# A change to a kernel

A Trainium2 kernel in raw Bass. Each change is traced through the code before it is run; then its result is given, and at the end why.

## The inputs

From the reference program:

~~~python
D_MODEL = 1024
BATCH = 1
SEQ = 256
DEPTH = 1
D_MIX = D_MODEL
D_ATT = D_MIX // 2
ATT_HEAD_DIM = 64
ATT_HEADS = D_ATT // ATT_HEAD_DIM
D_MLSTM = D_MIX - D_ATT
MLSTM_HEADS = 4
MLSTM_HEAD_DIM = D_MLSTM // MLSTM_HEADS
IN_WIDTH = 3 * D_ATT + 4 * D_MLSTM + 2 * MLSTM_HEADS
MOBA_BLOCK = 256
MOBA_TOPK = 3
MOBA_Q_CHUNK = 32
ROPE_THETA = 10000.0
MLSTM_CHUNK = 128
CONV_WIDTH = 4
N_GROUPS = 4
EXPERTS_PER_GROUP = 8
N_EXPERTS = N_GROUPS * EXPERTS_PER_GROUP
TOP_K_EXPERTS = 2
D_EXPERT = 512
MOE_BLOCK_ROWS = 256
NORM_EPS = 1e-6
NEG_INF = -1e30
DEPTH_2 = 2
N_MEM = 256
EPS = 1e-6
SEQ_WIDTH = 2 * D_MODEL
XA_HEADS = 4
XA_HEAD_DIM = D_MODEL // XA_HEADS
XA_WIDTH = XA_HEADS * XA_HEAD_DIM
MIX_WIDTH = SEQ_WIDTH + XA_WIDTH
GLA_HEADS = 4
GLA_DK = (D_MODEL // 2) // GLA_HEADS
GLA_DV = SEQ_WIDTH // GLA_HEADS
GLA_RANK = 16
GLA_TAU = 16.0
GLA_CHUNK = 64
S5_GROUP = 16
S5_GROUPS = SEQ_WIDTH // S5_GROUP
S5_STATE = 64
S5_CHUNK = 128
S5_DT_MIN = 1e-3
S5_DT_MAX = 1e-1
def setup_inputs(seed=0):
    out = dict(first_inputs(seed))
    for name, value in second_inputs(seed + 1).items():
        if name != "x":
            out[name + "_2"] = value
    return out
def setup_inputs(seed=0):
    import zlib
    import numpy as np
    out = dict(_drawn_inputs(seed))
    spreads = {}
    factors = {'norm1_g': 5.428,
     'conv_b': 8.0,
     'attn_out_g': 7.101,
     'mlstm_out_g': 8.0,
     'norm2_g': 3.912,
     'b_rg': 8.0,
     'b_re': 7.808,
     'norm_w_2': 3.109,
     'mem_norm_w_2': 8.0,
     'gla_gate_bias_2': 2.916,
     'gla_out_norm_w_2': 6.811,
     's5_lam_re_2': 200.0,
     's5_b_glu_2': 64.0,
     'final_norm_w_2': 22.489,
     's5_lam_im_2': 25.304,
     's5_log_step_2': 27.68,
     's5_b_re_2': 35.664,
     's5_b_im_2': 35.544,
     's5_c_re_2': 35.08,
     's5_c_im_2': 35.136}
    for name, (base, spread) in spreads.items():
        noise = np.random.default_rng([zlib.crc32(name.encode()), seed]).standard_normal(out[name].shape)
        drawn = base * np.exp(spread * noise) if base else spread * noise
        out[name] = jnp.asarray(drawn.astype(out[name].dtype))
    for name, factor in factors.items():
        out[name] = (out[name] * factor).astype(out[name].dtype)
    return out
~~~

## The kernel

This version passes the check below. Parts that the changes do not touch are left out, as marked.

~~~python
from contextlib import ExitStack
import numpy as np
import concourse.bass as bass
from concourse import mybir
F32 = mybir.dt.float32
F32R = mybir.dt.float32r
BF16 = mybir.dt.bfloat16
I32 = mybir.dt.int32
U32 = mybir.dt.uint32
ALU = mybir.AluOpType
ACT = mybir.ActivationFunctionType
AX = mybir.AxisListType.X
# ... lines 13 to 20 left out
RING = 3
# ... lines 22 to 63 left out
class Core:
    def __init__(self, nc, ctx, dram):
        self.nc, self.ctx, self.dram = nc, ctx, dram
        self.ring = self.sb("ring", [P, RING, TILE])
# ... lines 68 to 76 left out
        self.ps = ctx.enter_context(nc.psum_tensor("ps", [P, 8, 512], F32))
        self.stage_sems = None
        self.landed = [self.sem(f"weights_landed_{j}") for j in range(RING)]
        self.tile_done = self.sem("tile_done")
# ... lines 81 to 108 left out
    def slot(self, n, k=8):
        return self.ring[:, n % RING, :].rearrange("p (k n) -> p k n", k=k)
    def wait_tile(self, pe, n):
        pe.wait_ge(self.landed[n % RING], 16 * (n // RING + 1))
# ... lines 113 to 117 left out
def stream(k, sp, used_from, used_to):
    n0, n1 = used_from + RING, min(used_to + RING, T_END)
    def load(n, j):
        sp.wait_ge(k.tile_done, n - (RING - 1))
        sp.dma_start(k.ring[:, j, :], k.dram["weights"][n]).then_inc(k.landed[j], 16)
    body = (n1 - n0) // RING
    if body > 1:
        with sp.Fori(0, body) as i:
            for j in range(RING):
                sp.wait_ge(k.tile_done, i * RING + (n0 + j - (RING - 1)))
                sp.dma_start(k.ring[:, (n0 + j) % RING, :],
                             k.dram["weights"][bass.ds(i * RING + (n0 + j), 1)].rearrange("a p n -> (a p) n")
                             ).then_inc(k.landed[(n0 + j) % RING], 16)
        n0 += body * RING
    for n in range(n0, n1):
        load(n, n % RING)
# ... lines 134 to 162 left out
class TwoBanks:
# ... lines 164 to 179 left out
    def done(self, p):
        return self.piece_done if self.tile(p) is None else self.k.tile_done
    def full(self, p):
        if self.tile(p) is not None:
            return self.k.tile_done, self.tile(p) + 1
        return self.piece_done, sum(self.tile(q) is None for q, _o in self.pieces[:self.at[p] + 1])
# ... lines 186 to 189 left out
    w, bank = k.slot(n), banks.bank(p)
# ... lines 191 to 205 left out
    w, bank = k.slot(TILE_OF[p]), banks.bank(p)
# ... lines 207 to 225 left out
def stage_mix(k, a):
    nc, d = k.nc, k.dram
    with ExitStack() as ctx:
# ... lines 229 to 245 left out
        t4 = r2[0:4, :].rearrange("p (i t) -> p i t", i=8)
# ... lines 247 to 254 left out
        logf, cum, b, pm, mt, tmp, one = (t4[:, i, :] for i in range(7))
# ... lines 256 to 259 left out
        names = ("small_in", "mix_const_in", "pos_in", "rows_in", "x_in", "mem_in", "w_gate_in", "cexp_ready", "crep_ready",
# ... lines 261 to 263 left out
                 "scored", "masked", "exp_done", "p_turned", "pT_ready", "pv_done", "conv_done", "conv_silu_done",
# ... lines 265 to 267 left out
        (small_in, mix_const_in, pos_in, rows_in, x_in, mem_in, wg_in, cexp_ready, crep_ready, x_summed,
         x_rstd_ready, x_scaled, x_turned, hT_ready, mem_summed, mem_rstd_ready, mem_scaled, mem_turned, memT_ready,
         angles_ready, tables_ready, f_ready, f_exp, q4_zeroed, m_ready, e_ready, quads_ready, rotated, qk_turned, qkT_ready,
         scored, masked, expd, p_turned, pT_ready, pv_done, conv_done, silu_done, a_bc, d_masked, d_exp, s_raw, s_ready,
# ... lines 272 to 281 left out
        with nc.Block() as block:
            @block.sync
            def _(sp):
                def tile(n):
                    if n >= RING:
                        sp.wait_ge(k.tile_done, n - (RING - 1))
                    sp.dma_start(k.ring[:, n % RING, :], d["weights"][n]).then_inc(k.landed[n % RING], 16)
                sp.dma_start(k.cols[:], d["cols"]).then_inc(small_in, 16)
                sp.dma_start(k.const[:], d["consts"]).then_inc(small_in, 16)
                for n in range(RING):
# ... lines 292 to 306 left out
            def _(pe):
# ... lines 308 to 344 left out
                def score(hp):
# ... lines 346 to 352 left out
                    last.then_inc(scored, 1)
# ... lines 354 to 438 left out
                def out_half(i):
                    pe.wait_ge(mixT_ready, i + 1)
                    for n in range(N_OUT):
                        k.wait_tile(pe, TILE_OF[f"O{n}"])
                        w = k.slot(TILE_OF[f"O{n}"])
                        for t in range(TT):
# ... lines 445 to 447 left out
                            if i:
                                last.then_inc(k.tile_done if t else o_part, 1)
# ... lines 450 to 557 left out
            def _(dve):
# ... lines 559 to 613 left out
                dve.tensor_tensor(logf, logf, tmp, ALU.subtract)
# ... lines 615 to 619 left out
                dve.tensor_tensor(b, ig, cum, ALU.subtract)
# ... lines 621 to 630 left out
                dve.tensor_tensor(sc[:, 2:3], total, sc[:, 0:1], ALU.subtract)
# ... lines 632 to 637 left out
                dve.tensor_tensor(one, tmp, mt, ALU.subtract)
                dve.tensor_tensor(a_rows[:], cum, mt, ALU.subtract)
# ... lines 640 to 653 left out
                for t in range(TT):
# ... lines 655 to 662 left out
                    dve.tensor_tensor(dst[:, :, 0, :], dst[:, :, 0, :], swp[:, :, 0, :], ALU.subtract)
# ... lines 664 to 667 left out
                def mask(hp):
                    dve.wait_ge(scored, hp + 1)
# ... lines 670 to 784 left out
                for n in range(N_OUT):
                    for t in range(TT):
                        if t == 0:
                            dve.wait_ge(o_part, n + 1)
                        else:
                            dve.wait_ge(k.tile_done, TILE_OF[f"O{n}"] + 1)
# ... lines 791 to 799 left out
def stage_route(k, a):
    with ExitStack() as ctx:
# ... lines 802 to 821 left out
        with k.nc.Block() as block:
            @block.sync
            def _(sp):
                def tile(n):
                    sp.wait_ge(k.tile_done, n - (RING - 1))
                    sp.dma_start(k.ring[:, n % RING, :], k.dram["weights"][n]).then_inc(k.landed[n % RING], 16)
# ... lines 828 to 832 left out
                for j in range(RING):
# ... lines 834 to 837 left out
                for n in range(T_END_FIRST - RING, T_END_FIRST):
                    sp.wait_ge(k.tile_done, n + 1)
                    load_expert(k, sp, a, 1, n % RING)
# ... lines 841 to 917 left out
            def _(dve):
# ... lines 919 to 935 left out
                for t in range(TT):
                    dve.max_index(gi[:, t, :], gm[:, t, :], g8[:, t, :])
                    dve.tensor_scalar(ge[:, t, :], a["logits"][:, t, 0:4], gm[:, t, 0:1], None, ALU.subtract)
# ... lines 939 to 960 left out
                dve.tensor_tensor(dl[:], et[:, :, 1], et[:, :, 0], ALU.subtract).then_inc(gap_ready, 1)
# ... lines 962 to 970 left out
                dve.tensor_tensor(rest[:], h_tm, a["h2"][:, :, 0, :], ALU.subtract).then_inc(rest_ready, 1)
# ... lines 972 to 990 left out
                dve.tensor_tensor(a["h2"][:, :, 2, :], rest[:], a["h2"][:, :, 1, :], ALU.subtract)
# ... lines 992 to 1005 left out
def stage_experts(k, a):
    S2, HALF = 2 * SLOTS, TILE // 2
    with ExitStack() as ctx:
# ... lines 1009 to 1017 left out
        landed, rings = a["expert_landed"], (a["ring2"], k.ring)
# ... lines 1019 to 1027 left out
        with k.nc.Block() as block:
            @block.sync
            def _(sp):
                n_pass = passes(sp)
                def load(b, step, tile):
                    for j in range(3):
                        sp.wait_ge(done, step * 3 + (j + 1 + DONE0))
                        for h in range(2):
                            at = slice(h * HALF, (h + 1) * HALF)
                            sp.dma_start(rings[b][:, j, at], tile(j)[:, at]).then_inc(landed[b][j][h], 16)
# ... lines 1038 to 1046 left out
                for n in range(T_END_FIRST, T_END_FIRST + RING):
                    sp.wait_ge(done, n_pass * (3 * N_EXP) + (n % RING + 1 - 3 + DONE0))
                    sp.dma_start(k.ring[:, n % RING, :], k.dram["weights"][n]).then_inc(k.landed[n % RING], 16)
            @block.tensor
            def _(pe):
# ... lines 1052 to 1072 left out
                with pe.Fori(0, n_pass) as p:
                    with pe.Fori(0, N_EXP // 2) as i:
                        for b in range(2):
# ... lines 1076 to 1079 left out
                            for j in range(2):
                                for h in range(2):
                                    pe.wait_ge(landed[b][j][h], n_landed)
# ... lines 1083 to 1103 left out
                            for h in range(2):
                                pe.wait_ge(landed[b][2][h], n_landed)
# ... lines 1106 to 1161 left out
def stage_first_end(k, a):
    with ExitStack() as ctx:
# ... lines 1164 to 1171 left out
        with k.nc.Block() as block:
# ... lines 1173 to 1194 left out
            def _(act):
# ... lines 1196 to 1199 left out
                for t in range(TT):
                    act.wait_ge(*((half_done, 1) if t == 0 else (k.tile_done, T_END_FIRST + 1)))
# ... lines 1202 to 1219 left out
            def _(pe):
# ... lines 1221 to 1235 left out
                memory_half(1, range(KD // 2, KD)).then_inc(k.tile_done, 1)
def first_block(k, a):
    with ExitStack() as ctx:
        rows = k.hold_rows(("b_g1", "b_g2"), ctx)
        a |= {
# ... lines 1241 to 1245 left out
            "expert_landed": [[[k.sem(f"expert_landed_{b}_{j}_{h}") for h in range(2)] for j in range(RING)] for b in range(2)],
            "gate_rows_in": rows,
        }
        with ExitStack() as mixing:
            k.mix_const = k.sb("mix_const", [P, N_MIX_CONST], ctx=mixing)
            stage_mix(k, a)
        a["ring2"] = k.sb("ring2", [P, RING, TILE], ctx=ctx)
        a["h2"] = k.sb("h2", [P, TT, 3, D], BF16, ctx=ctx)
        a["norm_f"] = k.sb("norm_f", [P, D], ctx=ctx)
        a |= {"y": k.sb("y", [P, 512], ctx=ctx), "selT": k.sb("selT", [P, 2, TOK], ctx=ctx)}
        stage_route(k, a)
        stage_experts(k, a)
        stage_first_end(k, a)
OUT_ORDER = {"gla": ((0, 0), (0, 1), (0, 2), (1, 2), (1, 0), (1, 1)), "s5": ((0, 2), (0, 0), (0, 1), (1, 2), (1, 0), (1, 1))}
class OutProjection:
    PLACE = {"p1": (0, 0), "p6": (0, 1), "p5": (1, 0), "p7": (1, 1), "p4": (2, 0), "p3": (3, 0), "p2": (3, 1)}
    PRODUCTS = ("p1", "p6", "p5", "p7", "p4", "p3", "p2")
    def __init__(self, k, name, first, zT, bases, row_sums, weight_sums, ctx, sq=None):
        self.k, self.first, self.zT, self.bases, self.order = k, first, zT, bases, OUT_ORDER[name]
        self.row_sums, self.weight_sums = row_sums, weight_sums
        self.rows_ready = [k.sem(f"{name}_out_rows_ready_{kb}") for kb in range(3)]
        self.weights_ready = k.sem(f"{name}_out_weights_ready")
        self.bank_done = k.sem(f"{name}_out_bank_done")
        self.added = k.sem(f"{name}_out_added")
        self.summed = k.sem(f"{name}_out_squared")
        self.sq = k.sb(f"{name}_out_sq", [P, 512], ctx=ctx) if sq is None else sq
        self.part = k.sb(f"{name}_out_part", [P, TOK], ctx=ctx)
        self.ss = k.sb(f"{name}_out_ss", [P, TT, 2], ctx=ctx)
        self.rstd = k.sb(f"{name}_out_rstd", [P, TT], ctx=ctx)
        self.rstd_ready = k.sem(f"{name}_out_rstd_ready")
    def rows_of(self, kb):
        return [self.zT[:, 8 * kb + 4 * j:8 * kb + 4 * j + 4, t * P:(t + 1) * P] for t in range(TT) for j in range(2)]
    def weights_of(self, i):
        w = self.k.slot(self.first + i)
        return [w[:, 4 * j:4 * j + 4, TOK * n:TOK * n + TOK] for j in range(2) for n in range(2)]
    def sum_of(self, n, p):
        b, h = self.PLACE[p]
        return self.k.ps[:, self.bases[n] + b, TOK * h:TOK * h + TOK]
    def ends(self, i):
        n = self.order[i][0]
        return all(m != n for m, _kb in self.order[i + 1:])
    def dve_rows(self, dve, kb):
        a11, a12, a21, a22 = self.rows_of(kb)
        s1, s2, s4 = self.row_sums[kb]
        dve.tensor_tensor(s1, a21, a22, ALU.add)
        dve.drain()
        dve.tensor_tensor(s2, s1, a11, ALU.subtract)
# ... lines 1293 to 1311 stand in the diff
        k.wait_tile(pe, self.first + i)
        pe.wait_ge(self.rows_ready[kb], 1)
        pe.wait_ge(self.weights_ready, i + 1)
        a11, a12, s3, a22 = self.rows_of(kb)
        b11, t3, b21, b22 = self.weights_of(i)
        s1, s2, s4 = self.row_sums[kb]
        t1, t2, t4 = self.weight_sums[i % 2]
        factors = {"p1": (a11, b11), "p2": (a12, b21), "p3": (s4, b22), "p4": (a22, t4), "p5": (s1, t1), "p6": (s2, t2),
                   "p7": (s3, t3)}
        for p in products:
            rows, w = factors[p]
            for kk in range(4):
                last = pe.matmul(self.sum_of(n, p), rows[:, kk, :], w[:, kk, :],
                                 start=(first and kk == 0 and self.PLACE[p][1] == 0), stop=(self.ends(i) and kk == 3),
                                 skip_group_check=True)
            if p == self.PRODUCTS[-1]:
                last.then_inc(k.tile_done, 1)
            elif self.ends(i) and p in ("p6", "p7", "p4"):
                last.then_inc(self.bank_done, 1)
    def dve_add(self, dve, n):
        x11, x12, x21, x22 = (self.k.x[:, t, n * 512 + TOK * h:n * 512 + TOK * h + TOK] for t in range(TT) for h in range(2))
        v, add = self.part[:], lambda x, y: dve.tensor_tensor(x, x, y, ALU.add)
        dve.wait_ge(self.bank_done, 3 * n + 1)
        dve.tensor_copy(v, self.sum_of(n, "p1"))
        dve.drain()
        add(x11, v)
        dve.drain()
        add(v, self.sum_of(n, "p6"))
        dve.drain()
        add(x12, v)
        add(x21, v)
        add(x22, v)
        dve.drain()
        dve.wait_ge(self.bank_done, 3 * n + 2)
        add(x21, self.sum_of(n, "p7"))
        add(x12, self.sum_of(n, "p5"))
        add(x22, self.sum_of(n, "p7"))
        dve.drain()
        add(x22, self.sum_of(n, "p5"))
        dve.wait_ge(self.bank_done, 3 * n + 3)
        add(x21, self.sum_of(n, "p4")).then_inc(self.added, 1)
        dve.wait_ge(self.k.tile_done, self.first + max(i for i in range(6) if self.order[i][0] == n) + 1)
        add(x12, self.sum_of(n, "p3"))
        add(x11, self.sum_of(n, "p2")).then_inc(self.added, 1)
# ... lines 1356 to 1368 left out
def stage_gla_layer(k, a):
    with ExitStack() as ctx:
# ... lines 1371 to 1384 left out
        lr, li, ls, th, red, redc, t1, t2, ar, ai = (sb(f"s5_{x}", [P, 64]) for x in (
            "lam_re", "lam_im", "log_step", "th", "red", "redc", "t1", "t2", "ar", "ai"))
# ... lines 1387 to 1401 left out
        (low_in, half_done, out_dve, out_act, r_done, rT_ready, g_pre, abs_ready, log_ready, g_ready, cum_done, exp_done,
         dec_ready, turned, qkT_ready, att_done, att_ready, upd_done, state_ready, tile_out, o_ready, o_copied, summed,
         rstd_ready, o_normed, o_turned, z_ready, scored, max_ready, xa_exp_done, p_ready, p_turned, pT_ready,
# ... lines 1405 to 1424 left out
        def wait_half(engine, i):
            engine.wait_ge(k.tile_done if i % 2 else half_done, T_GLA + i // 2 + 1 if i % 2 else i // 2 + 1)
# ... lines 1427 to 1430 left out
        with k.nc.Block() as block:
# ... lines 1432 to 1441 left out
            def _(pe):
                def half(i):
# ... lines 1444 to 1459 left out
                    last.then_inc(k.tile_done if h else half_done, 1)
# ... lines 1461 to 1507 left out
                    for t in range(TT):
                        last = pe.transpose(endT_ps[:, h, t, :], key[0:64, t, h * P:(h + 1) * P], k.c("ident")[0:64, 0:64])
                last.then_inc(turned, 1)
                half(8)
                pe.wait_ge(qkT_ready, 1)
                for h in range(4):
                    for t in range(TT):
                        s = slice(t * P, (t + 1) * P)
                        last = pe.matmul(k.ps[:, 4 + h // 2, 256 * (h % 2) + t * P:256 * (h % 2) + (t + 1) * P],
                                         kT[:, h, s], qT[:, h, s], start=True, stop=True)
                for h in range(4):
                    for t in range(TT):
                        last = pe.matmul(cross_ps[:, 2 * h + t, :], endT[:, h, t, :], qT[:, h, t * P + 64:(t + 1) * P],
                                         start=True, stop=True)
                last.then_inc(att_done, 1)
                for i in range(9, 12):
                    half(i)
                pe.wait_ge(att_ready, 1)
                pe.wait_ge(out_act, 12 - DVE_HALVES)
                for h in range(4):
                    update(0, h)
                half(12)
                pe.wait_ge(state_ready, 4)
                intra(0).then_inc(o_ready, 1)
                half(13)
                pe.wait_ge(tile_out, 1)
                intra(1)
                inter(1).then_inc(o_ready, 1)
                half(14)
                for i in range(15, 22):
                    half(i)
                for r in range(2):
                    pe.wait_ge(o_normed, 1)
                    if r:
                        pe.wait_ge(z_ready, 1)
                    turn(k, pe, v[:, :, r * 1024:(r + 1) * 1024], KD, fm(lo), o_turned)
                    half(22 + r)
                for i in range(24, HALVES):
                    half(i)
                pe.wait_ge(out_act, HALVES - DVE_HALVES)
                for h in range(4):
                    for t in range(TT):
                        for c in range(2):
# ... lines 1551 to 1556 stand in the diff
                    for m in range(2):
                        for t in range(TT):
                            last = pe.transpose(t_ps[:, h, m, t * P:(t + 1) * P], p[:, 2 * h + t, m * P:(m + 1) * P],
                                                k.c("ident"))
                last.then_inc(p_turned, 1)
                out.pe_tile(pe, 1, out.PRODUCTS[:4])
                pe.wait_ge(pT_ready, 1)
                for f in range(8):
                    for m in range(2):
                        last = pe.matmul(fm(hi)[:, f, :], vm[:, m, f * P:(f + 1) * P], pT[:, f // 2, m, :],
                                         start=(m == 0), stop=(m == 1))
                last.then_inc(xa_out, 1)
                out.pe_tile(pe, 1, out.PRODUCTS[4:])
                out.pe_tile(pe, 2)
                pe.wait_ge(z_ready, 3)
                out.pe_tile(pe, 3)
                out.pe_tile(pe, 4)
                pe.wait_ge(ab_ready, 1)
                pe.wait_ge(out.added, 2)
                pe.transpose(k.ps[:, 0, 0:P], ab[:].rearrange("p c n -> p (c n)"), k.c("ident")).then_inc(ab_turned, 1)
                out.pe_tile(pe, 5)
                pe.wait_ge(ab_copied, 1)
                for j, t in enumerate((1, 0)):
                    pe.wait_ge(s5_scaled, j + 1)
                    for f in range(KD):
                        last = pe.transpose(hT_ps[:, t, f // 4, f % 4], xn[:, t, f * P:(f + 1) * P], k.c("ident"))
                        if f % 4 == 3:
                            last.then_inc(s5_turned, 1)
            @block.scalar
            def _(act):
                def take(i):
                    wait_half(act, i)
                    act.activation(half_dst(i), half_bank(i), ACT.Silu if i in Z_HALVES else ACT.Copy).then_inc(out_act, 1)
                act.wait_ge(abs_ready, 1)
                act.activation(lg, lg, ACT.Exp, scale=-1.0)
                act.drain()
                act.activation(lg, lg, ACT.Ln, bias=1.0).then_inc(log_ready, 1)
                take(4)
                act.wait_ge(cum_done, 1)
                act.activation(eq[:], two(2), ACT.Exp)
                act.activation(ek[:], two(2), ACT.Exp, scale=-1.0)
                act.activation(lg, two(4), ACT.Exp)
                act.activation(decay[:], k.ps[:, 0, 0:16], ACT.Exp).then_inc(exp_done, 1)
                for i in range(5, 16):
                    take(i)
                act.wait_ge(o_copied, 1)
                for t in range(TT):
                    for h in range(4):
                        i = 4 * t + h
                        act.activation(junk[:], v[:, t, h * 512:(h + 1) * 512], ACT.Square,
                                       accum_out=ss[:, i:i + 1]).then_inc(summed, 1)
                        act.drain()
                for i in range(16, HALVES):
                    take(i)
                act.wait_ge(max_ready, 1)
                for i in range(8):
                    last = act.activation(p[:, i, :], s_ps[:, i, :], ACT.Exp, bias=mx[:, i:i + 1], scale=1.0 / 16.0,
                                          accum_out=rs[:, i:i + 1])
                last.then_inc(xa_exp_done, 1)
                act.wait_ge(lam_in, 48)
                act.activation(ls[:], ls[:], ACT.Exp).then_inc(dt_ready, 1)
                act.wait_ge(args_ready, 1)
                act.activation(a["decay"][:], a["decay"][:], ACT.Exp)
                act.activation(ai[:], red[:], ACT.Sin)
                act.activation(ar[:], redc[:], ACT.Sin).then_inc(trig_ready, 1)
                out.act_squares(act, 0)
                act.wait_ge(ab_turned, 1)
                act.activation(ab_T[:], k.ps[:, 0, 0:P], ACT.Copy).then_inc(ab_copied, 1)
                act.wait_ge(ab_copied, 1)
                act.dma_start(k.dram["s5_ab_rows"].rearrange("c n p -> (c n) p"), ab_T[:]).then_inc(ab_out, 16)
                out.act_squares(act, 1)
            @block.gpsimd
# ... lines 1629 to 1634 stand in the diff
                def take(i):
                    wait_half(dve, i)
                    dve.tensor_copy(half_dst(i), half_bank(i)).then_inc(out_dve, 1)
                dve.memset(a["half_pi"][:], float(np.pi / 2))
                take(0)
                dve.wait_ge(r_done, 1)
                dve.tensor_copy(rT[:], k.ps[0:16, 2, 0:TOK]).then_inc(rT_ready, 1)
                take(1)
                dve.wait_ge(g_pre, 1)
                dve.tensor_tensor(g, two(0), bc(k.row("gla_bias"), 1, TT), ALU.add)
                dve.drain()
                dve.scalar_tensor_tensor(out=lg, in0=g, scalar=-1.0, in1=g, op0=ALU.mult, op1=ALU.max).then_inc(abs_ready, 1)
                take(2)
                dve.wait_ge(log_ready, 1)
                dve.scalar_tensor_tensor(out=g, in0=g, scalar=0.0, in1=lg, op0=ALU.min, op1=ALU.subtract)
                dve.drain()
                dve.tensor_scalar(g, g, 1.0 / 16.0, None, ALU.mult).then_inc(g_ready, 1)
                take(3)
                dve.drain()
                dve.wait_ge(exp_done, 1)
                dve.scalar_tensor_tensor(out=q, in0=q, scalar=128 ** -0.5, in1=eq[:], op0=ALU.mult, op1=ALU.mult)
                dve.tensor_tensor(ek[:], key, ek[:], ALU.mult)
                dve.drain()
                dve.tensor_tensor(key, key, lg, ALU.mult).then_inc(dec_ready, 1)
                dve.memset(att, 0.0)
                dve.wait_ge(turned, 9)
                dve.tensor_copy(qT[:], fm(two(0)))
                dve.tensor_copy(endT[:], endT_ps)
                dve.tensor_copy(kT[:], fm(two(2))).then_inc(qkT_ready, 1)
                dve.drain()
                dve.wait_ge(att_done, 1)
                dve.copy_predicated(att, bc(k.c("chunk_tri"), 1, 8).bitcast(U32),
                                    k.ps[:, 4:6, :].rearrange("p b (i t) -> p (b i) t", i=4))
                for h in range(4):
                    dve.tensor_scalar(qT[:, h, 192:256], qT[:, h, 192:256], decay[:, 2 * (4 + h):2 * (4 + h) + 1], None, ALU.mult)
                dve.drain()
                dve.tensor_copy(att[0:64, :, 64:128], cross_ps).then_inc(att_ready, 1)
                for h in range(5):
                    if h < 4:
                        dve.wait_ge(upd_done, h + 1)
                        dve.tensor_scalar(state[:, h, :], state_ps(h)[:, 0, :], decay[:, 2 * h + 1:2 * h + 2], None, ALU.mult)
                    if h:
                        dve.tensor_tensor(state[:, h - 1, :], state[:, h - 1, :], state_ps(h - 1)[:, 1, :], ALU.add
                                          ).then_inc(state_ready, 1)
                    dve.drain()
                dve.wait_ge(o_ready, 1)
                dve.tensor_copy(v[:, 0, :].rearrange("p (h e) -> p h e", h=4), lo).then_inc(tile_out, 1)
                dve.wait_ge(o_ready, 2)
                dve.tensor_copy(v[:, 1, :].rearrange("p (h e) -> p h e", h=4), lo).then_inc(o_copied, 1)
                dve.wait_ge(rstd_ready, 1)
                for t in range(TT):
                    for h in range(4):
                        o = v[:, t, h * 512:(h + 1) * 512]
                        i = 4 * t + h
                        last = dve.scalar_tensor_tensor(out=o, in0=o, scalar=rstd[:, i:i + 1], in1=k.row("gla_out_g"),
                                                        op0=ALU.mult, op1=ALU.mult)
                last.then_inc(o_normed, 1)
                for r in range(2):
                    dve.wait_ge(o_turned, KD * (r + 1))
                    dve.wait_ge(out_act, 16 + 4 * r - DVE_HALVES)
                    z = zT[:, 8 * r:8 * r + 8, :]
# ... lines 1696 to 1703 stand in the diff
                dve.tensor_scalar(mx[:], mx[:], -1.0 / 16.0, None, ALU.mult).then_inc(max_ready, 1)
                dve.wait_ge(xa_exp_done, 1)
                dve.reciprocal(rs[:], rs[:])
                dve.drain()
                for i in range(8):
                    last = dve.tensor_scalar(p[:, i, :], p[:, i, :], rs[:, i:i + 1], None, ALU.mult)
# ... lines 1710 to 1722 stand in the diff
                dve.drain()
                range_reduce(dve, red[:], t1[:], th[:])
                dve.drain()
                dve.tensor_scalar(a["turns"][:], red[:], 1.0 / TWO_PI, None, ALU.mult)
                quarter_turn(dve, redc[:], t1[:], red[:]).then_inc(args_ready, 1)
                dve.wait_ge(trig_ready, 1)
                dve.tensor_tensor(ab[:, 0, :], ar[:], a["decay"][:], ALU.mult)
                dve.tensor_tensor(ab[:, 1, :], ai[:], a["decay"][:], ALU.mult)
                dve.tensor_tensor(t1[:], lr[:], lr[:], ALU.mult)
                dve.tensor_tensor(t2[:], li[:], li[:], ALU.mult)
                dve.drain()
                dve.sem_inc(ab_ready, 1)
                dve.tensor_tensor(a["decay"][:], a["decay"][:], a["decay"][:], ALU.mult)
                dve.tensor_scalar(ar[:], ab[:, 0, :], -1.0, None, ALU.add)
                dve.tensor_tensor(t1[:], t1[:], t2[:], ALU.add)
                dve.drain()
                dve.reciprocal(t1[:], t1[:])
                dve.tensor_tensor(th[:], ar[:], lr[:], ALU.mult)
                dve.tensor_tensor(red[:], ab[:, 1, :], li[:], ALU.mult)
                dve.tensor_tensor(redc[:], ab[:, 1, :], lr[:], ALU.mult)
                dve.tensor_tensor(t2[:], ar[:], li[:], ALU.mult)
                dve.drain()
                dve.tensor_tensor(th[:], th[:], red[:], ALU.add)
                dve.tensor_tensor(redc[:], redc[:], t2[:], ALU.subtract)
                dve.drain()
                pairs = lambda x: x.rearrange("p (q j) -> p q j", j=4)
                coef_re, coef_im = a["coef"][:, 0], a["coef"][:, 1]
                dve.tensor_tensor(coef_re[:, :, 0, :], pairs(th[:]), pairs(t1[:]), ALU.mult)
                dve.tensor_tensor(coef_im[:, :, 0, :], pairs(redc[:]), pairs(t1[:]), ALU.mult)
                dve.drain()
                dve.tensor_tensor(pairs(th[:]), coef_re[:, :, 0, :], pairs(ab[:, 0, :]), ALU.mult)
                dve.tensor_tensor(pairs(t2[:]), coef_im[:, :, 0, :], pairs(ab[:, 1, :]), ALU.mult)
                dve.tensor_tensor(pairs(red[:]), coef_re[:, :, 0, :], pairs(ab[:, 1, :]), ALU.mult)
                dve.tensor_tensor(pairs(redc[:]), coef_im[:, :, 0, :], pairs(ab[:, 0, :]), ALU.mult)
                dve.drain()
                dve.tensor_tensor(coef_re[:, :, 1, :], pairs(th[:]), pairs(t2[:]), ALU.subtract)
                dve.tensor_tensor(coef_im[:, :, 1, :], pairs(red[:]), pairs(redc[:]), ALU.add)
# ... lines 1760 to 1767 stand in the diff
                    dve.tensor_scalar(xn[:, t, :], k.x[:, t, :], out.rstd[:, t:t + 1], None, ALU.mult).then_inc(s5_scaled, 1)
                gain = k.col("norm_w_2", 8, KD)
                for j, t in enumerate((1, 0)):
                    for b in range(2):
                        dve.wait_ge(s5_turned, 2 * j + b + 1)
                        dve.tensor_tensor(k.hT[:, 4 * b:4 * b + 4, t * P:(t + 1) * P], hT_ps[:, t, b],
                                          bc(gain[:, 4 * b:4 * b + 4], 2, P), ALU.mult)
def stage_s5_scan(k, a):
    with ExitStack() as ctx:
        sb = lambda name, s: k.sb(name, s, ctx=ctx)
        S = TOK // 2
        b_fm, b_sm, a_fm = sb("b_raw", [P, 2, 2, P]), sb("b_by_state", [P, 2, 2, P]), sb("s5_a_rows", [P, 2, 2, P])
        ab, t_ab = sb("ab_bar", [P, 2, P]), sb("ab_tmp", [P, 2, 2, P])
        craw, cb, ct = sb("c_raw", [P, 2, 4, 2, 32]), sb("c_bar", [P, 2, 2, 2, 4, 32]), sb("c_tmp", [P, 2, 2, 4, 32])
        skip, own = sb("skip", [P, P]), sb("pair_diag", [P, P])
        sin, cos = ([sb(f"s5_{x}{i}", [P, 4, S]) for i in range(2)] for x in ("sin", "cos"))
        z_re, z_im, t_re, t_im = (sb(f"s5_{x}", [P, 4, S]) for x in ("z_re", "z_im", "t_re", "t_im"))
        x_re, x_im = (sb(f"s5_{x}", [P, 4, S + 1]) for x in ("x_re", "x_im"))
        b_in, c_in, bs_in = ([k.sem(f"s5_{x}_in_{i}") for i in range(2)] for x in ("b", "c", "b_by_state"))
        names = ("own_in", "c_bar_ready", "ab_bar_ready", "bu_done", "bu_used", "n_ready", "frac_ready", "turn_ready",
                 "table_used", "rotated", "skip_done", "skip_ready", "y_done", "y_out", "first_half_done", "half_out")
        (own_in, cb_ready, ab_ready, bu_done, bu_used, n_ready, frac_ready, turn_ready, table_used, rotated, skip_done,
         skip_ready, y_done, y_out, half_done, half_out) = (k.sem(f"s5_{x}") for x in names)
        N = 16
        even = k.c("iota256").rearrange("p (c e) -> p e c", e=2)[:, 0, :]
        u_of = lambda q: a["uT"][:, q, :].rearrange("p (c e) -> p e c", e=2)
        vr, vi = (k.ps[:, 0:4, c * S:(c + 1) * S] for c in range(2))
        dsts = [a["uT"][:, 4 * m:4 * m + 4, :] for m in range(4)] + [a["zT"][:, 4 * m:4 * m + 4, :] for m in range(6)]
        dsts += [a["xqT"][:, 4 * m:4 * m + 4, :] for m in range(2)] + [a["kmT"][:, 4 * m:4 * m + 4, :] for m in range(2)]
        dsts += [a["vm"][:, :, m * 512:(m + 1) * 512] for m in range(2)]
        n_half = 2 * len(dsts)
        halves_of = [[2 * q + 2, 2 * q + 3] for q in range(14)] + [[30], [31]]
        def half_bank(i):
            bank = k.ps[:, 6 + i % 2, :]
            return bank if i >= 28 else bank.rearrange("p (f t) -> p f t", f=2)
        with k.nc.Block() as block:
            @block.sync
            def _(sp):
                def load_b(q):
                    sp.dma_start(b_fm[:, q % 2], k.dram["s5_b"][q]).then_inc(b_in[q % 2], 16)
                    for j in range(4):
                        sp.dma_start(a_fm[32 * j:32 * j + 32, q % 2], k.dram["s5_ab_rows"][:, 4 * q + j, :]
                                     .partition_broadcast(32)).then_inc(b_in[q % 2], 16)
# ... lines 1811 to 1814 left out
                def load_tile(m):
                    sp.wait_ge(k.tile_done, T_S5 + m - (RING - 1))
                    sp.dma_start(k.ring[:, (T_S5 + m) % RING, :], k.dram["weights"][T_S5 + m]
                                 ).then_inc(k.landed[(T_S5 + m) % RING], 16)
# ... lines 1819 to 1825 left out
                load_tile(RING)
                for q in range(N):
# ... lines 1828 to 1834 left out
                    for i in halves_of[q]:
                        if i % 2:
                            load_tile(i // 2 + RING)
# ... lines 1838 to 1854 left out
            def _(pe):
                def half(i):
# ... lines 1857 to 1872 left out
                    last.then_inc(k.tile_done if h else half_done, 1)
# ... lines 1874 to 1920 left out
            def _(act):
# ... lines 1922 to 1938 left out
                def take(i):
                    act.wait_ge(k.tile_done if i % 2 else half_done, T_S5 + i // 2 + 1 if i % 2 else i // 2 + 1)
# ... lines 1941 to 1957 left out
            def _(dve):
                def fraction(q):
                    b = q % 2
                    dve.wait_ge(n_ready, q + 1)
                    for j in range(4):
                        last = dve.scalar_tensor_tensor(out=sin[b][:, j, :], in0=even,
                                                        scalar=a["turns"][:, 4 * q + j:4 * q + j + 1], in1=sin[b][:, j, :],
                                                        op0=ALU.mult, op1=ALU.subtract)
                    last.then_inc(frac_ready, 1)
                def step_in(q):
# ... lines 1968 to 1972 left out
                    dve.tensor_tensor(ab[:, 0, :], t_ab[:, 0, 0, :], t_ab[:, 1, 1, :], ALU.subtract)
# ... lines 1974 to 1985 left out
                for q in range(N):
# ... lines 1987 to 1999 left out
                    dve.tensor_tensor(z_im[:], z_im[:], t_im[:], ALU.subtract)
# ... lines 2001 to 2014 left out
                    dve.tensor_tensor(e_re, e_re, t_re[:], ALU.subtract)
# ... lines 2016 to 2020 left out
def stage_s5_out(k, a, out_dram):
    with ExitStack() as ctx:
# ... lines 2023 to 2026 left out
        names = ("xa1_scored", "xa1_max_ready", "xa1_exp_done", "xa1_p_ready", "xa1_turned", "xa1_pT_ready", "xa1_out_done",
                 "y_gelu", "z_silu", "sig_ready", "z_ready", "xa1_z_ready", "sig_used", "stored", "normed")
        (scored, max_ready, exp_done, p_ready, turned, pT_ready, out_done, y_gelu, z_silu, sig_ready, z_ready,
# ... lines 2030 to 2041 left out
        with k.nc.Block() as block:
# ... lines 2043 to 2052 left out
            def _(pe):
                def glu(n):
# ... lines 2055 to 2057 left out
                    for r in range(2):
# ... lines 2059 to 2068 left out
                        last.then_inc(k.tile_done, 1)
# ... lines 2070 to 2074 left out
                last.then_inc(scored, 1)
# ... lines 2076 to 2098 left out
            def _(act):
# ... lines 2100 to 2104 left out
                    last = act.activation(p[:, i, :], s_ps[:, i, :], ACT.Exp, bias=mx[:, i:i + 1], scale=1.0 / 16.0,
                                          accum_out=rs[:, i:i + 1])
                last.then_inc(exp_done, 1)
                act.activation(zT[:], zT[:], ACT.Silu).then_inc(z_silu, 1)
                for n in range(4):
                    act.wait_ge(k.tile_done, T_GLU + 2 * n + 2)
                    if n >= 2:
                        act.wait_ge(sig_used, n - 1)
                    for f in range(4):
                        last = act.activation(sig[:, n % 2, f, :], gate_ps(n)[:, f, :], ACT.Sigmoid,
                                              bias=k.col("s5_b_glu", 4 * n + f))
                    last.then_inc(sig_ready, 1)
                for n in range(2):
                    out.act_squares(act, n)
            @block.vector
            def _(dve):
                dve.wait_ge(scored, 1)
                dve.tensor_reduce(mx[:], s_ps[:], AX, ALU.max)
                dve.drain()
                dve.tensor_scalar(mx[:], mx[:], -1.0 / 16.0, None, ALU.mult).then_inc(max_ready, 1)
                dve.wait_ge(exp_done, 1)
                dve.reciprocal(rs[:], rs[:])
                dve.drain()
                for i in range(8):
                    last = dve.tensor_scalar(p[:, i, :], p[:, i, :], rs[:, i:i + 1], None, ALU.mult)
                last.then_inc(p_ready, 1)
                dve.wait_ge(y_gelu, 2)
                dve.wait_ge(z_silu, 1)
                dve.tensor_tensor(zT[:, 0:16, :], zT[:, 0:16, :], uT[:], ALU.mult)
                dve.wait_ge(turned, 1)
                dve.tensor_copy(pT[:], t_ps[:]).then_inc(pT_ready, 1)
                dve.drain()
                def gate(n):
                    z = zT[:, 4 * n:4 * n + 4, :]
                    dve.wait_ge(sig_ready, n + 1)
                    dve.tensor_tensor(z, z, sig[:, n % 2], ALU.mult).then_inc(z_ready, 1)
                    dve.drain()
                    dve.sem_inc(sig_used, 1)
                gate(0)
                gate(1)
                dve.wait_ge(out_done, 1)
                z = zT[:, 16:24, :]
                dve.tensor_tensor(z, z, o_ps[:], ALU.mult).then_inc(xa_z_ready, 1)
# ... lines 2148 to 2163 stand in the diff
                    dve.wait_ge(out.rstd_ready, j + 1)
                    dve.scalar_tensor_tensor(out=k.x[:, t, :], in0=k.x[:, t, :], scalar=out.rstd[:, t:t + 1],
# ... lines 2166 to 2171 stand in the diff
        a = {"zT": k.sb("zT", [P, 24, TOK], ctx=ctx), **mem}
        for n in ("decay", "turns"):
            a[n] = k.sb(f"s5_{n}", [P, 64], ctx=ctx)
        a["coef"] = k.sb("s5_coef", [P, 4, 16, 2, 4], ctx=ctx)
        a["half_pi"] = k.sb("half_pi", [P, 1], ctx=ctx)
        stage_gla_layer(k, a)
        k.clear_stage_sems()
        a |= {"uT": k.sb("uT", [P, 16, TOK], ctx=ctx), "xqT": k.sb("s5_xqT", [P, 8, TOK], ctx=ctx)}
        stage_s5_scan(k, a)
        stage_s5_out(k, a, out)
def build(nc, dram, out):
    with ExitStack() as ctx:
        k = Core(nc, ctx, dram)
        mem = {"kmT": k.sb("kmT", [P, 8, TOK]), "vm": k.sb("vm", [P, TT, 1024])}
        first_block(k, dict(mem))
        k.clear_stage_sems()
        tail(k, mem, out)
def constants():
    c = {"consts": np.zeros((P, N_CONST), np.float32), "mix_consts": np.zeros((P, N_MIX_CONST), np.float32)}
    p = np.arange(P)
    def put(name, value):
        group, table = ("consts", CONSTS) if name in CONSTS else ("mix_consts", MIX_CONSTS)
        a, b = table[name]
        c[group][:, a:b] = np.asarray(value, np.float32).reshape(P, -1)
    put("ident", np.eye(P))
    q = p[:, None, None] + P * np.arange(TT)[None, :, None]
    put("causal", np.where(np.arange(TOK)[None, None, :] <= q, 0.0, NEG))
    put("causal_t", np.where(p[:, None] <= p[None, :], 0.0, NEG))
    put("inv_freq", np.tile(np.float32(10000.0) ** (-np.arange(32, dtype=np.float32) / np.float32(32)), (P, 1)))
    put("iota64", np.tile(np.arange(2 * SLOTS) % SLOTS, (P, 1)))
    hot = np.zeros((P, 4, P))
    for h in range(4):
        hot[h, h] = 1.0
    put("one_hot4", hot)
    same = p[:, None] // 64 == p[None, :] // 64
    put("chunk_tri", same & (p[:, None] <= p[None, :]))
    put("chunk_suffix", same & (p[:, None] > p[None, :]))
    put("chunk_ind", p[:, None] // 64 == np.arange(2)[None, :])
    put("iota256", np.tile(np.arange(TOK), (P, 1)))
    put("minus_half", np.full((P, 16), -0.5))
    put("before", p[:, None] < p[None, :])
    put("ones", np.ones((P, P)))
    put("quarters", np.tile(p[:, None] % 32 == 0, (1, P)))
# ... lines 2215 to 2304 left out
~~~

## The check

Each version is built for the chip and then run in the instruction-level simulator with its race detector on. The run must end, and the outputs must be finite and agree with the reference within bounds. A version can fail by a data race, a semaphore race, a deadlock, NaN or inf, wrong values, a read of memory that it has not written, or a refusal by the build. The simulator fills memory that was never written with NaN and refuses most reads of bytes that still belong to an earlier tile.

## Change 1, to the kernel above

~~~diff
--- before.py
+++ after.py
@@ -1293,19 +1293,19 @@
         dve.drain()
         dve.tensor_tensor(s4, a12, s2, ALU.subtract)
         dve.tensor_tensor(a21, a11, a21, ALU.subtract).then_inc(self.rows_ready[kb], 1)
-    def dve_weights(self, dve, i):
+    def pool_weights(self, pool, i):
         n = self.first + i
         b11, b12, b21, b22 = self.weights_of(i)
         t1, t2, t4 = self.weight_sums[i % 2]
-        dve.wait_ge(self.k.landed[n % RING], 16 * (n // RING + 1))
+        pool.wait_ge(self.k.landed[n % RING], 16 * (n // RING + 1))
         if i >= 2:
-            dve.wait_ge(self.k.tile_done, n - 1)
-        dve.tensor_tensor(t1, b12, b11, ALU.subtract)
-        dve.drain()
-        dve.tensor_tensor(t2, b22, t1, ALU.subtract)
-        dve.tensor_tensor(b12, b22, b12, ALU.subtract)
-        dve.drain()
-        dve.tensor_tensor(t4, b21, t2, ALU.subtract).then_inc(self.weights_ready, 1)
+            pool.wait_ge(self.k.tile_done, n - 1)
+        pool.tensor_tensor(t1, b12, b11, ALU.subtract)
+        pool.drain()
+        pool.tensor_tensor(t2, b22, t1, ALU.subtract)
+        pool.tensor_tensor(b12, b22, b12, ALU.subtract)
+        pool.drain()
+        pool.tensor_tensor(t4, b21, t2, ALU.subtract).then_inc(self.weights_ready, 1)
     def pe_tile(self, pe, i, products=PRODUCTS):
         k, (n, kb) = self.k, self.order[i]
         first = all(m != n for m, _kb in self.order[:i])
@@ -1551,6 +1551,7 @@
                             last = pe.matmul(s_ps[:, 2 * h + t, :], xqT[:, 2 * h + c, t * P:(t + 1) * P],
                                              kmT[:, 2 * h + c, :], start=(c == 0), stop=(c == 1))
                 last.then_inc(scored, 1)
+                pe.wait_ge(z_ready, 2)
                 out.pe_tile(pe, 0)
                 pe.wait_ge(p_ready, 1)
                 for h in range(4):
@@ -1629,6 +1630,8 @@
             def _(pool):
                 pool.wait_ge(summed, 8)
                 rsqrt_mean(k, pool, rstd[:], ss[:], 512).then_inc(rstd_ready, 1)
+                for i in range(6):
+                    out.pool_weights(pool, i)
                 out.pool_rstd(pool)
             @block.vector
             def _(dve):
@@ -1696,8 +1699,6 @@
                     dve.tensor_tensor(z, z, fm(lo), ALU.mult).then_inc(z_ready, 1)
                     dve.drain()
                     out.dve_rows(dve, r)
-                for i in range(2):
-                    out.dve_weights(dve, i)
                 dve.wait_ge(scored, 1)
                 dve.tensor_reduce(mx[:], s_ps[:], AX, ALU.max)
                 dve.drain()
@@ -1710,13 +1711,11 @@
                 last.then_inc(p_ready, 1)
                 dve.wait_ge(p_turned, 1)
                 dve.tensor_copy(pT, t_ps).then_inc(pT_ready, 1)
-                out.dve_weights(dve, 2)
                 dve.wait_ge(xa_out, 1)
                 z = zT[:, 16:24, :]
                 dve.tensor_tensor(z, z, fm(hi), ALU.mult).then_inc(z_ready, 1)
                 dve.drain()
                 out.dve_rows(dve, 2)
-                out.dve_weights(dve, 3)
                 dve.wait_ge(dt_ready, 1)
                 dve.tensor_tensor(a["decay"][:], lr[:], ls[:], ALU.mult)
                 dve.tensor_tensor(th[:], li[:], ls[:], ALU.mult)
@@ -1760,8 +1759,6 @@
                 dve.drain()
                 dve.tensor_scalar(a["coef"][:, 2:4], a["coef"][:, 0:2], -1.0, None, ALU.mult)
                 out.dve_add(dve, 0)
-                out.dve_weights(dve, 4)
-                out.dve_weights(dve, 5)
                 out.dve_add(dve, 1)
                 for j, t in enumerate((1, 0)):
                     dve.wait_ge(out.rstd_ready, j + 1)
@@ -2148,16 +2145,10 @@
                 dve.drain()
                 out.dve_rows(dve, 2)
                 gate(2)
-                out.dve_weights(dve, 0)
                 out.dve_rows(dve, 0)
                 gate(3)
-                out.dve_weights(dve, 1)
                 out.dve_rows(dve, 1)
-                out.dve_weights(dve, 2)
-                out.dve_weights(dve, 3)
                 out.dve_add(dve, 0)
-                out.dve_weights(dve, 4)
-                out.dve_weights(dve, 5)
                 dve.wait_ge(rows_in, 16)
                 out.dve_add(dve, 1)
                 for j, t in enumerate((1, 0)):
@@ -2166,6 +2157,9 @@
                                              in1=k.row("final_norm"), op0=ALU.mult, op1=ALU.mult).then_inc(normed, 1)
             @block.gpsimd
             def _(pool):
+                pool.wait_ge(scored, 1)
+                for i in range(6):
+                    out.pool_weights(pool, i)
                 out.pool_rstd(pool)
 def tail(k, mem, out):
     with ExitStack() as ctx:
~~~

### Trace

1. The diff, hunk by hunk.
- `dve_weights` becomes `pool_weights`: the same four subtractions on GpSimd, touching ring slot `n % RING`, `weight_sums[i % 2]`, `landed`, `tile_done` and `weights_ready`.
- GLA tensor queue: `pe.wait_ge(z_ready, 2)` is added before `out.pe_tile(pe, 0)`.
- GLA GpSimd queue: six `pool_weights` stand between `rsqrt_mean` and `pool_rstd`.
- GLA vector queue: weights 0 to 5 are removed from four places.
- S5 output vector queue: weights 0 to 5 are removed.
- S5 output GpSimd queue: `pool.wait_ge(scored, 1)`, then six `pool_weights`.

2. Operand legality. `weights_of` gives views of `k.slot(n)`, which is the ring `[P, RING, TILE]` made by `self.sb`. PE takes `weight_sums` as the moving operand, and PE has no PSUM read port, so they are in SBUF too. All operands cover the same 128 partitions. The Trainium skill's GPSIMD page bars PSUM, and no operand here is PSUM.

3. Dependencies inside one call. `t1` is written and then read by `pool.tensor_tensor(t2, b22, t1, ALU.subtract)`. Do the eight cores see each other late? The GPSIMD page warns of this for partitions that a different core wrote. Here each partition is produced and consumed by the same core, and `pool.drain()` stands between. `t2` and the in-place `b12` are drained before `t4`, whose completion increments `weights_ready`. PE therefore sees all four results.

4. Buffer reuse, with i from 0 to 5 and F = `self.first`. Call i=0 uses set 0 and i=1 uses set 1, with no `tile_done` wait. Call i=2 waits `tile_done >= F+1`, which is tile F done. Call i=5 waits for F+4, which is tile F+3 done, the last user of set 1. The increment is on `PRODUCTS[-1]`, p2, so the split call `out.pe_tile(pe, 1, out.PRODUCTS[:4])` does not raise it early. The reuse is ordered.

5. Semaphores. Could the wait on `landed[n % RING]` at `16 * (n // RING + 1)` be met by increments of the next load of that slot? That load needs `tile_done >= n+1`. Tile n cannot finish before `pe.wait_ge(self.weights_ready, i + 1)`, which needs this very Pool call. So the next load is later. `weights_ready` now rises from one engine in order, from 1 to 6.

6. Pool ahead of vector in GLA. What can Pool overwrite early? The vector queue used to hold weights 0 behind both `o_turned` waits. Pool now holds it behind `summed` 8 and the landing of tile F. A load of n waits `n - (RING - 1)`, so tile F needs `tile_done >= F-2`, meaning tile F-3 is done.
The queue of vector takes 0 to 3 and scalar takes from 4, and `zT` has 24 blocks at two per half, so halves 12 to 23 fill `zT` and 24 to 27 the queries. This count rests on inference: `HALVES` is not printed, but 28 fits `range(24, HALVES)`. Tile F-3 then ends with half 23.
PE issues `half(22 + r)` after `turn(k, pe, v...)`, and matmuls complete in program order. So PE's GLA reads of `v`, `qT`, `kT`, `endT`, `att` and `state` are over, and `o_normed` has been met, before Pool writes. Any scratch dead by then is safe. The assignment of `weight_sums` is in left-out lines.

7. Could `weight_sums` share bytes with `p`, `pT` or `xqT`? In the old order set 0 and set 1 were written before `scored` was waited for, while `xqT` was still to be read and `p` still to be written. Set 0 was read by tile 0 before `p_turned`. The new order widens this backwards, which step 6 covers.

8. PSUM in GLA. The old `weights_ready` 1 came after both `fm(lo)` reads by vector. PE's first product could now reach those banks while vector still reads them for r=1. The added `pe.wait_ge(z_ready, 2)` is raised by that read, `dve.tensor_tensor(z, z, fm(lo), ALU.mult).then_inc(z_ready, 1)`, so it closes. For tile 1's split, `p_ready` and `pT_ready` are explicit. For tile 3, `pe.wait_ge(z_ready, 3)` covers `fm(hi)`. The bank 0 transpose waits `out.added` 2.

9. Removed vector waits and drains in GLA. Old weights 2 made vector wait for tile F before `dve_rows(dve, 2)`. Could a shared row-sum buffer lose its order? `xa_out` comes from PE after the whole of tile 0, so the order stands. `dve_add` has its own `bank_done` and `tile_done` waits, and it drains before `part` is overwritten. The coefficient steps have their own drains.

10. Cycles. PE tile 5 needs Pool 5, which needs tile F+3. Tile 3 needs `z_ready` 3, from vector after `xa_out`, after tile 1's first four products. Tile 1 needs Pool 1, which needs only a landing. `pool_rstd` comes after Pool 5, and only the late normalisation waits for it. Between tiles 4 and 5 PE waits `ab_ready` and `out.added` 2, which are fed by vector, scalar and tiles 0 to 2. There is no cycle.

11. S5 output, scratch. Weights 0 used to follow `gate(2)` and weights 1 `gate(3)`. With eight gate tiles (`T_GLU + 2 * n + 2`), if F = T_GLU+8, tile F lands after tile T_GLU+5, so `glu(2)` is finished on PE. Tile F+1 lands after T_GLU+6, while the last gate tile may still read its inputs. If set 1 lay over `uT`, that would race. The `weight_sums` argument is in left-out lines. The added `scored` wait covers bytes last read by the scores, such as `xqT`; nothing printed puts the sums on `uT` or `sig`.

12. S5 output, PSUM. Tile 0 uses kb 2, so `rows_ready[2]` puts it after `gate(1)` and after the `o_ps` read. It no longer follows `gate(2)`. Would the first sums meet `gate_ps`? The bases are left out. In the old order tile 0 could already start before `gate(3)`, so its banks were either not those of `gate_ps` or had another guard against the last gate read. The second base starts at tile 3, after tile 2's `rows_ready[1]`, which is raised after `gate(3)` and hence after all scalar reads of `gate_ps`.

13. S5 output, vector order. Each `gate` drains, so `dve_rows(dve, 0)` reads settled data after gates 0 and 1, and `dve_rows(dve, 1)` after gates 2 and 3. Rows 0 needed nothing from the removed calls.

14. Weighing. The arithmetic is unchanged and no cycle appears. The riskiest new access is Pool's early write of `weight_sums`, ordered by `pool.wait_ge(self.k.landed[n % RING], 16 * (n // RING + 1))` behind PE's earlier tiles. The PSUM hazard in GLA is closed by `pe.wait_ge(z_ready, 2)`. What remains is a possible overlap in S5 output that printed lines do not show; it would be a data race. The forecast is a pass.

Verdict before the run: it passes the check (chance of passing: 73 in 100).

### Result

The version passed the check. It also gave the right result on a Trainium2 chip.

## Why change 1 passed

A near version failed with a data race:

~~~text
PsumBankConflict: PSUM bank conflict (core 0): PE WRITE(ps) and the earlier DVE READ(ps) both use PSUM bank 0, partitions 0-31, and nothing orders them: the earlier instruction is DVE instruction #510 and engine PE is only synchronized with DVE instructions through #509.
Prior Instruction I-3382 : DVE TensorTensor wait:S[half_out_act]>=16 out=[dt.float32@zT_set+2048:[[6144, 128], [1, 2048]]] in=[dt.float32@zT_set+2048:[[6144, 128], [1, 2048]], dt.float32@ps_set:[[4096, 128], [1, 2048]]] op=AluOpType.mult  update:S[gla_z_ready]++1
[cut]
~~~

From that version to this one:

~~~diff
--- before.py
+++ after.py
@@ -1552,4 +1552,5 @@
                                              kmT[:, 2 * h + c, :], start=(c == 0), stop=(c == 1))
                 last.then_inc(scored, 1)
+                pe.wait_ge(z_ready, 2)
                 out.pe_tile(pe, 0)
                 pe.wait_ge(p_ready, 1)
~~~

The easiest break was in PSUM. With the weight sums on GpSimd, `weights_ready` no longer stands behind the vector queue's two `fm(lo)` reads. `out.pe_tile(pe, 0)` also waits `rows_ready[0]`, but that follows only the first read, through `out.dve_rows(dve, r)` with r = 0.

The near version lacks only `pe.wait_ge(z_ready, 2)`. Its message names PE WRITE against DVE instruction #510, a TensorTensor multiply that updates `gla_z_ready`. That instruction's `zT` offset, 2048 = 8 × 256, and its wait of 16 mark it as the r = 1 trip. Its PSUM input runs over 2048 fp32 values from bank 0, which is four banks. PE was ordered only through #509, likely the end of `dve_rows` for r = 0. The part of the message shown does not name the PE instruction; likely it is a first matmul of tile 0.

In this version the wait needs the increment attached to that very read, so the read is complete before PE writes. In the kernel before the change, weights 0 was issued on the vector queue after the r loop, so `weights_ready` protected the banks.

The rule is in the PSUM page: two engines must not touch one bank and quadrant at once. The message applies it.

The chip run gave the right result.

The trace in hindsight. Step 8 decided it: it saw that `weights_ready` lost its place behind both `fm(lo)` reads and closed this with the added wait. The recounts hold: F+1 and F+4 for reuse, `tile_done >= F-2` for the landing, `z_ready` 2 for the second read.

Step 6 rested on inferred half counts and an unseen `weight_sums` assignment; steps 7 and 11 on the same assignment. Step 12 rested on unseen bases and gate banks. It argued about the last gate but did not close tile 0 against the scalar read for `gate(2)`, which the old order covered. The simulator pass settles these doubts for the checker; the lines that close them are not printed.

To carry over. When a producer moves to another engine, list the earlier reads on its old queue that its semaphore also covered, and check that each PSUM bank the consumer then writes is still ordered behind the last such read.
